# A change to a kernel

A Trainium2 kernel in raw Bass. Each change is traced through the code before it is run; then its result is given, and at the end why.

## The inputs

From the reference program:

~~~python
D_MODEL = 1024
BATCH = 1
SEQ = 1024
DEPTH = 2
A_HEAD_DIM = 64
A_WIDTH = D_MODEL // 2
A_HEADS = A_WIDTH // A_HEAD_DIM
A_DECAY_LORA = 32
A_ICLR_LORA = 32
A_COLS = 4 * A_WIDTH + A_DECAY_LORA + A_ICLR_LORA
A_GN_EPS = 64e-5
B_HEAD_DIM = 64
B_WIDTH = D_MODEL // 2
B_HEADS = B_WIDTH // B_HEAD_DIM
B_KV_HEADS = 2
B_GROUP = B_HEADS // B_KV_HEADS
B_KV_WIDTH = B_KV_HEADS * B_HEAD_DIM
B_COLS = 2 * B_WIDTH + 2 * B_KV_WIDTH
WINDOW = 128
BLOCK = 128
REL_BUCKETS = 32
REL_MAX_DIST = 128
C_KEY_DIM = 128
C_VAL_DIM = 128
C_HEADS = D_MODEL // C_KEY_DIM
C_WIDTH = C_HEADS * C_VAL_DIM
C_COLS = 4 * C_WIDTH
CHUNK = 64
NORM_EPS = 1e-6
NEG_INF = -1e30
kernel_name = 'hybrid_rwkv7_swa_hgrn2_trunk'
_drawn_inputs = setup_inputs
def setup_inputs(seed: int = 0) -> dict:
    key = jax.random.key(seed)
    ks = jax.random.split(key, 23)
    def nrm(k, shape, scale):
        return jax.random.normal(k, shape, jnp.float32) * scale
    def gain(k, n):
        return 1.0 + nrm(k, (n,), 0.05)
    return {
        'x': nrm(ks[0], (BATCH, SEQ, D_MODEL), 1.0),
        'rel_bias_table': nrm(ks[1], (REL_BUCKETS, B_HEADS), 0.5),
        'lower_bounds': nrm(ks[2], (DEPTH, C_HEADS * C_KEY_DIM), 0.1),
        'l0_pre_norm': gain(ks[3], D_MODEL),
        'l0_post_norm': gain(ks[4], D_MODEL),
        'l0_w_in': nrm(ks[5], (D_MODEL, A_COLS + B_COLS), D_MODEL ** -0.5),
        'l0_w_out': nrm(ks[6], (A_WIDTH + B_WIDTH, D_MODEL), (A_WIDTH + B_WIDTH) ** -0.5),
        'a_mu': jax.random.uniform(ks[7], (A_COLS,), jnp.float32),
        'a_w0': jax.random.uniform(ks[8], (A_WIDTH,), jnp.float32, minval=-6.0, maxval=1.0),
        'a_w2': nrm(ks[9], (A_DECAY_LORA, A_WIDTH), 0.1),
        'a_a0': nrm(ks[10], (A_WIDTH,), 0.5),
        'a_a2': nrm(ks[11], (A_ICLR_LORA, A_WIDTH), A_ICLR_LORA ** -0.5),
        'a_k_k': 0.85 + nrm(ks[12], (A_WIDTH,), 0.05),
        'a_k_a': gain(ks[13], A_WIDTH),
        'a_r_k': nrm(ks[14], (A_HEADS, A_HEAD_DIM), 0.1),
        'a_ln_w': gain(ks[15], A_WIDTH),
        'a_ln_b': nrm(ks[16], (A_WIDTH,), 0.01),
        'b_sinks': nrm(ks[17], (B_HEADS,), 1.0),
        'l1_pre_norm': gain(ks[18], D_MODEL),
        'l1_post_norm': gain(ks[19], D_MODEL),
        'l1_w_in': nrm(ks[20], (D_MODEL, C_COLS), D_MODEL ** -0.5),
        'l1_w_out': nrm(ks[21], (C_WIDTH, D_MODEL), C_WIDTH ** -0.5),
        'c_norm_w': gain(ks[22], C_VAL_DIM),
    }
def setup_inputs(seed=0):
    import zlib
    import numpy as np
    out = dict(_drawn_inputs(seed))
    spreads = {}
    factors = {'lower_bounds': 7.187, 'a_ln_b': 6.51, 'b_sinks': 8.0}
    for name, (base, spread) in spreads.items():
        noise = np.random.default_rng([zlib.crc32(name.encode()), seed]).standard_normal(out[name].shape)
        drawn = base * np.exp(spread * noise) if base else spread * noise
        out[name] = __import__('jax').numpy.asarray(drawn.astype(out[name].dtype))
    for name, factor in factors.items():
        out[name] = (out[name] * factor).astype(out[name].dtype)
    return out
~~~

## The kernel

This version passes the check below. Parts that the changes do not touch are left out, as marked.

~~~python
from contextlib import ExitStack
import numpy as np
import concourse.bass as bass
from concourse import mybir
ALU = mybir.AluOpType
ACT = mybir.ActivationFunctionType
AX = mybir.AxisListType
F32 = mybir.dt.float32
F32R = mybir.dt.float32r
P = 128
D = 1024
T = 1024
KT = D // P
HALF = 512
C = 128
NC = T // C
HD = 64
PAIRS = 4
LEVELS = 7
LORA = 64
NORM_EPS = 1e-6
GN_EPS = 64e-5
DECAY = float(np.exp(-0.5))
BUCKETS = 32
A_COLS = 2112
COL_R, COL_K, COL_V, COL_LORA, COL_AG = 0, 512, 1024, 1536, 1600
COL_Q, COL_BK, COL_BV, COL_BG = A_COLS, A_COLS + 512, A_COLS + 640, A_COLS + 768
KV = 2
HEADS_C = 8
NEG = -1e30
SLAB_LORA = 0
SLAB_A = 1
SLAB_V = SLAB_A + 4 * PAIRS
SLAB_B = SLAB_V + 1
SLAB_O0 = SLAB_B + 5 * KV
SLAB_C = SLAB_O0 + 8
SLAB_O1 = SLAB_C + 4 * HEADS_C
SLABS = SLAB_O1 + 8
RAW_KINDS = 11
MU, W0, A0, KK, KA, RK, LNW, LNB = 0, 4, 5, 6, 7, 8, 9, 10
OMU, W0H, A0H, KAH, OKAH = 11, 15, 16, 17, 18
KINDS = 19
PRE0, POST0, PRE1, POST1, LB0, LB1, CN, MUL = 44, 52, 60, 68, 76, 84, 92, 93
ROWS = 94
CI, CO64, CM, CL, CN7 = 0, 128, 256, 768, 896
CONSTS = CN7 + 128 * LEVELS
# ... lines 47 to 60 left out
def bucket_table():
    c = np.zeros((BUCKETS, 768), np.float32)
    half = BUCKETS // 2
    c[:, 384:768] = NEG
    for m in range(128, 256):
        dist = 255 - m
        far = half + int(np.log(np.float32(max(dist, 1)) / half) / np.log(128 / half) * half)
        c[dist if dist < half else min(far, BUCKETS - 1), m] = 1.0
        c[:, 384 + m] = 0.0
    return c
class Steps:
    def __init__(self, eng, sem):
        self.eng, self.sem, self.n, self.i, self.per, self.start = eng, sem, 0, None, 0, 0
    def on(self, ins):
        ins.then_inc(self.sem, 1)
        self.n += 1
    def wait(self):
        self.eng.wait_ge(self.sem, self.n if self.i is None else self.i * self.per + self.n)
    def enter(self, i, per):
        self.i, self.per, self.start = i, per, self.n
    def leave(self, times):
        assert self.n - self.start == self.per, (self.n - self.start, self.per)
        self.n, self.i = self.start + self.per * times, None
def trunk(nc, x, table, lbs, pre0, post0, w_in0, w_out0, mu, w0, w2, a0, a2, k_k, k_a, r_k, ln_w,
          ln_b, sinks, pre1, post1, w_in1, w_out1, c_norm, cst_in, buckets, scratch, out):
    with ExitStack() as ctx:
        def sb(name, shape, dt=F32):
            return ctx.enter_context(nc.sbuf_tensor(name, shape, dt))
        def sem(name):
            return ctx.enter_context(nc.semaphore(name))
        bank = [ctx.enter_context(nc.psum_tensor(f"bank{i}", [P, HALF], F32)) for i in range(8)]
        PJ, SC, ZB, DP, SQ = bank[0:2], bank[2:4], bank[4], bank[5:7], bank[7]
# ... lines 93 to 99 left out
        cst = sb("cst", [P, CONSTS])
        work = sb("work", [P, 9 * T + 64])
        par_raw = sb("par_raw", [ROWS, P])
        par = sb("par", [P, KINDS, 4])
        oth = sb("oth", [P, ROWS - 44])
        lbp = sb("lbp", [P, 6, 8])
        pp = sb("pp", [P, KINDS])
        rms = sb("rms", [P, 16])
        lw = sb("lw", [LORA, HALF])
        lwp = sb("lwp", [LORA, P])
        rkm = sb("rkm", [P, P])
        eps = sb("eps", [P, 4])
        fac = sb("fac", [P, 2, 8])
        sinkb = sb("sinkb", [P, 8])
        tb = sb("tb", [BUCKETS, 8])
        soft = sb("soft", [P, 2, 24])
        lbc = sb("lbc", [P, 2])
        ones_all = sb("ones_all", [P, P])
        reset_c = sb("reset_c", [P, HALF])
        ident = cst[:, CI:CI + P]
        ones64 = cst[:, CO64:CO64 + P]
        own_act, own_dve, own_pool = (sem(f"own_{e}") for e in ("act", "dve", "pool"))
# ... lines 122 to 128 left out
        sc_full = [sem(f"sc_full{i}") for i in range(2)]
# ... lines 130 to 146 left out
        pt_full = [sem(f"pt_full{i}") for i in range(2)]
        pt_copied = [sem(f"pt_copied{i}") for i in range(2)]
        y_hi, y_split, x_again, h_ready, h_hi_ready, h_lo_ready, sq_ready, sq_used, norm_ready, final_ready = (
            sem(n) for n in ("y_hi", "y_split", "x_again", "h_ready", "h_hi_ready", "h_lo_ready", "sq_ready",
                             "sq_used", "norm_ready", "final_ready"))
        xt_full, xt_added, out_full, out_copied, out_done = (
            [sem(f"{n}{i}") for i in range(2)] for n in ("xt_full", "xt_added", "out_full", "out_copied", "out_done"))
        lb_step, lb_exp, lb_ready, ln_ready, gcc_ready, expc_ready, kc_ready, qc_ready = (
            sem(n) for n in ("lb_step", "lb_exp", "lb_ready", "ln_ready", "gcc_ready", "expc_ready", "kc_ready", "qc_ready"))
        tc_ready, inc_full, oc_full, oc_copied, sc_state, osq_ready, orn_ready = (
            sem(n) for n in ("tc_ready", "inc_full", "oc_full", "oc_copied", "sc_state", "osq_ready", "orn_ready"))
        head_done = sem("head_done")
        ysq_ready, ynorm_ready = sem("ysq_ready"), sem("ynorm_ready")
        def phase_end(eng, k):
            eng.drain().then_inc(phase_done, 1)
            eng.wait_ge(phase_done, 5 * (k + 1))
        def buf(n):
            return work[:, 4 * 1032 + n * T:4 * 1032 + (n + 1) * T]
        xt = [zT[:, j, :] for j in range(2)]
        xn = [zT[:, 2 + j, :] for j in range(2)]
# ... lines 167 to 188 left out
        def load_slab(sp, s, slot, uses, src):
            if not (isinstance(s, int) and s < 2):
                sp.wait_ge(w_split, s - 1)
            sp.dma_start(w_raw[:, slot, :, 0:src.shape[-1]], src).then_inc(w_in[slot], 16)
        def split_slab(pool, own, s, slot, uses, n=P):
            pool.wait_ge(w_in[slot], uses * 16 + 16)
            if not (isinstance(s, int) and s < 2):
                pool.wait_ge(proj_full[1], s - 1)
            own.on(nc.gpsimd.tensor_tensor(w_hi[:, slot, :, 0:n], w_raw[:, slot, :, 0:n],
                                           wide(zeros[:, 0:n], KT), ALU.add))
            own.wait()
            nc.gpsimd.tensor_tensor(w_lo[:, slot, :, 0:n], w_raw[:, slot, :, 0:n],
                                    w_hi[:, slot, :, 0:n], ALU.subtract).then_inc(w_split, 1)
        def project(pe, s, slot, m=P):
            pe.wait_ge(w_split, s + 1)
# ... lines 204 to 214 left out
        def columns(w, c0, n=P):
            return w.rearrange("(k p) c -> p k c", p=P)[:, :, c0:c0 + n]
        def columns_at(w, c0, i, step):
            return w.rearrange("(k p) c -> p k c", p=P)[:, :, bass.ds(i * step + c0, P)]
        def at(i, per, n):
            return i * per + n
        zeros = sb("zeros", [P, P])
        def wide(ap, n):
            return ap.rearrange("p (o m) -> p o m", o=1).broadcast_to([ap.shape[0], n, ap.shape[1]])
        def each(ap, n):
            return ap.rearrange("p (m o) -> p m o", o=1).broadcast_to([ap.shape[0], ap.shape[1], n])
        X0 = 8
        def sync_0(sp):
            sp.dma_start(cst[:], cst_in).then_inc(const_in, 16)
            sp.wait_ge(par_zeroed, 1)
            rows = [(0, 12, mu[0:1536]), (12, 4, mu[1600:2112]), (16, 4, w0), (20, 4, a0), (24, 4, k_k),
# ... lines 231 to 238 left out
            for tile in range(NC):
# ... lines 240 to 243 left out
                if tile == 1:
# ... lines 245 to 247 left out
                    sp.dma_start(bk, buckets).then_inc(small_in, 16)
                    sp.dma_start(sinkb[:], sinks.rearrange("(o h) -> o h", o=1).broadcast_to([P, 8])).then_inc(small_in, 16)
            sp.wait_ge(bias_row, 1)
            sp.dma_start(scratch.rearrange("q h m -> h q m"),
                         brow.rearrange("h (o m) -> h o m", o=1).broadcast_to([8, P, 384])).then_inc(scr_out, 16)
            sp.wait_ge(scr_out, 16)
        def pool_0(pool, own):
            nc.gpsimd.memset(par_raw[:], 0.0).then_inc(par_zeroed, 1)
            own.on(nc.gpsimd.memset(zeros[:], 0.0))
            nc.gpsimd.memset(ones_all[:], 1.0)
            for n, v in enumerate((NORM_EPS, GN_EPS, 20 * float(np.log(2.0)), 1.0)):
                ins = nc.gpsimd.memset(eps[:, n:n + 1], v)
            ins.then_inc(eps_ready, 1)
            for tile in range(NC):
                j = tile % 2
                pool.wait_ge(hi_ready, tile + 1)
                nc.gpsimd.tensor_tensor(h_lo[:, :, tile * P:(tile + 1) * P], hf[j],
                                        h_hi[:, :, tile * P:(tile + 1) * P], ALU.subtract).then_inc(lo_ready, 1)
        def tensor_0(pe):
            pe.wait_ge(const_in, 16)
            pe.wait_ge(par_in, 16 * 16)
            nc.tensor.transpose(ZB[:, 0:ROWS], par_raw[:], cst[0:ROWS, CI:CI + ROWS]).then_inc(par_full, 1)
            for tile in range(NC):
                j = tile % 2
                pe.wait_ge(xn_ready, tile + 1)
                for b in range(2):
                    if tile:
                        pe.wait_ge(sc_free[b], tile)
                    for k in range(4):
                        kk = 4 * b + k
                        mm = nc.tensor.transpose(SC[b][:, k * P:(k + 1) * P], xn[j][:, kk * P:(kk + 1) * P], ident)
                    mm.then_inc(sc_full[b], 1)
            pe.wait_ge(small_in, 16 * 5)
            nc.tensor.matmul(DP[0][0:8, 0:384], tb[:], bk[:, 0:384], start=True, stop=True).then_inc(bias_full, 1)
        def scalar_0(act, own):
            act.wait_ge(eps_ready, 1)
            for tile in range(NC):
                j = tile % 2
                act.wait_ge(x_in[j], 16 * (tile // 2 + 1))
                if tile >= 2:
                    act.wait_ge(sc_full[1], tile - 1)
                own.on(nc.scalar.activation(xn[j], xt[j], ACT.Square, accum_out=rms[:, j:j + 1]))
                own.wait()
                own.on(nc.scalar.activation(rms[:, 2 + j:3 + j], rms[:, j:j + 1], ACT.Ln, scale=1.0 / D, bias=eps[:, 0:1]))
                own.wait()
                nc.scalar.activation(rms[:, 4 + j:5 + j], rms[:, 2 + j:3 + j], ACT.Exp, scale=-0.5).then_inc(rstd_ready, 1)
                act.wait_ge(sc_free[1], tile + 1)
                act.wait_ge(sc_free[0], tile + 1)
                nc.scalar.activation(h_hi[:, :, tile * P:(tile + 1) * P], hf[j], ACT.Copy).then_inc(hi_ready, 1)
        def vector_0(dve, own):
# ... lines 298 to 311 left out
            for tile in range(NC):
                j = tile % 2
                dve.wait_ge(rstd_ready, tile + 1)
                nc.vector.tensor_scalar(xn[j], xt[j], rms[:, 4 + j:5 + j], None, ALU.mult).then_inc(xn_ready, 1)
                if tile >= 2:
                    dve.wait_ge(lo_ready, tile - 1)
                for b in range(2):
                    dve.wait_ge(sc_full[b], tile + 1)
                    nc.vector.tensor_tensor(hf[j][:, 4 * b:4 * b + 4, :], SC[b][:].rearrange("p (k t) -> p k t", k=4),
                                            each(oth[:, PRE0 - 44 + 4 * b:PRE0 - 44 + 4 * b + 4], P),
                                            ALU.mult).then_inc(sc_free[b], 1)
            dve.wait_ge(bias_full, 1)
            nc.vector.tensor_tensor(brow, DP[0][0:8, 0:384], bk[0:8, 384:768], ALU.add).then_inc(bias_row, 1)
        def sync_a(sp):
            load_slab(sp, SLAB_LORA, 0, 0, columns(w_in0, COL_LORA, LORA))
            with sp.Fori(0, PAIRS) as i:
                for q, col in enumerate((COL_R, COL_K, COL_V, COL_AG)):
                    load_slab(sp, at(i, 4, SLAB_A + q), (SLAB_A + q) % 2, at(i, 2, (SLAB_A + q) // 2),
                              columns_at(w_in0, col, i, P))
# ... lines 331 to 343 left out
        GROUPS = NC // 2
        def tensor_a(pe):
            project(pe, SLAB_LORA, 0, LORA)
            with pe.Fori(0, PAIRS) as i:
# ... lines 348 to 352 left out
                for r in range(2):
                    for h in range(2):
                        pe.wait_ge(sc_free[h], at(i, 18, use))
                        nc.tensor.matmul(SC[h][:], lwp[32 * r:32 * r + 32, :],
                                         lora[32 * r:32 * r + 32, h * HALF:(h + 1) * HALF],
                                         start=True, stop=True).then_inc(sc_full[h], 1)
                    use += 1
                pe.wait_ge(ksq_ready, at(i, 1, 1))
# ... lines 361 to 657 left out
        SB = X0 + 18 * PAIRS
# ... lines 659 to 666 left out
        GROUPS_B = KV * NC
        sm = soft[:]
        B_SLABS = [("v", 0), ("k", 0), ("q", 0), ("q", 1), ("g", 0), ("g", 1),
                   ("k", 1), ("q", 2), ("q", 3), ("g", 2), ("g", 3)]
        B_FIRST = 6
        def sync_b(sp):
            sp.dma_start(bias[:], bass.AP(scratch.tensor, 127, [[8 * 384 - 1, P], [384, 8], [1, 256]])).then_inc(scr_in, 16)
            for n, (kind, a) in enumerate(B_SLABS):
                s = SLAB_V + n
                if kind == "k":
                    load_slab(sp, s, s % 2, s // 2, columns(w_in0, COL_BK + a * HD, HD))
                    sp.dma_start(w_raw[:, s % 2, :, HD:P], columns(w_in0, COL_BK + a * HD, HD)).then_inc(w_in[s % 2], 16)
                else:
                    load_slab(sp, s, s % 2, s // 2,
                              columns(w_in0, {"v": COL_BV, "q": COL_Q, "g": COL_BG}[kind] + a * P))
        def pool_b(pool, own):
            extra = [0, 0]
            for n, (kind, a) in enumerate(B_SLABS):
                s = SLAB_V + n
                extra[s % 2] += kind == "k"
                split_slab(pool, own, s, s % 2, s // 2 + extra[s % 2])
# ... lines 688 to 737 left out
            def turn(grp):
                pe.wait_ge(o_ready, grp + 1)
                if grp:
                    pe.wait_ge(y_out, grp)
                for qi in range(2):
                    mm = nc.tensor.transpose(ZB[:, qi * P:(qi + 1) * P], ob[:, grp % 2, qi * P:(qi + 1) * P], ident)
                mm.then_inc(ot_full, 1)
# ... lines 745 to 755 left out
            def evacuate(n):
                kind, a = B_SLABS[n]
                dst = {"v": [vch], "k": kd, "q": qb, "g": [yT[:, 4 + m, :] for m in range(4)]}[kind][a]
                for h in range(2):
                    act.wait_ge(proj_full[h], SLAB_V + n + 1)
                    nc.scalar.activation(dst[:, h * HALF:(h + 1) * HALF], PJ[h][:],
                                         ACT.Silu if kind == "g" else ACT.Copy,
                                         scale=HD ** -0.5 if kind == "q" else 1.0).then_inc(proj_free[h], 1)
# ... lines 764 to 770 left out
            def probs(grp):
                n = grp % NC
                lo = P if n == 0 else 0
                v = grp % 2
                act.wait_ge(m_ready, 2 * grp + 2)
                if grp >= 2:
                    act.wait_ge(pt_full[1], grp - 1)
                for h in range(4):
                    nc.scalar.activation(ps[:, v, h, lo:], ps[:, v, h, lo:], ACT.Exp, bias=sm[:, v, 4 + h:5 + h],
                                         accum_out=sm[:, v, 12 + h:13 + h]).then_inc(p_ready, 1)
                nc.scalar.activation(sm[:, v, 16:20], sm[:, v, 8:12], ACT.Exp).then_inc(es_ready, 1)
            def copy_p(grp):
                act.wait_ge(pt_full[1], grp + 1)
                if grp >= 2:
                    act.wait_ge(o_full, grp - 1)
                a = 1 if grp % NC == 0 else 0
                nc.scalar.activation(pt[:, grp % 2, 2:4, a:2, :],
                                     DP[1][:].rearrange("p (h a q) -> p h a q", h=2, a=2)[:, :, a:2, :],
                                     ACT.Copy).then_inc(pt_copied[1], 1)
# ... lines 790 to 796 left out
        def vector_b(dve, own):
            def row_max(grp):
# ... lines 799 to 819 left out
                own.wait()
                nc.vector.tensor_scalar(sm[:, v, 4:8], sm[:, v, 0:4], -1.0, None, ALU.mult).then_inc(m_ready, 1)
                nc.vector.tensor_tensor(sm[:, v, 8:12], sinkb[:, 4 * j:4 * j + 4], sm[:, v, 0:4],
                                        ALU.subtract).then_inc(m_ready, 1)
            def copy_p(grp):
                dve.wait_ge(pt_full[0], grp + 1)
# ... lines 826 to 844 left out
            def gate(grp):
                j, n = grp // NC, grp % NC
                if n == 0:
                    dve.wait_ge(proj_free[1], SLAB_V + (6 if j == 0 else 11))
                    dve.wait_ge(proj_free[0], SLAB_V + (6 if j == 0 else 11))
                dve.wait_ge(ot_full, grp + 1)
                y = yT[:, 4 + 2 * j:6 + 2 * j, n * P:(n + 1) * P]
                nc.vector.tensor_tensor(y, ZB[:, 0:256].rearrange("p (a t) -> p a t", a=2), y, ALU.mult).then_inc(y_out, 1)
            for grp in range(GROUPS_B + 2):
                if grp < GROUPS_B:
# ... lines 855 to 861 left out
        SO = [SB + GROUPS_B, SB + GROUPS_B + 2 + 5 * HEADS_C]
        xin = yT
        def sync_o(sp, layer, w_out):
            base = (SLAB_O0, SLAB_O1)[layer]
            with sp.Fori(0, 4) as i:
                for q in range(2):
                    s = base + q
                    load_slab(sp, at(i, 2, s), s % 2, None, columns_at(w_out, q * P, i, 2 * P))
            if layer == 0:
                sp.wait_ge(y_split, 8)
                for t in range(NC):
                    sp.dma_start(xin[:, t, :], x[t * P:(t + 1) * P, :]).then_inc(x_again, 16)
        def pool_o(pool, own, layer):
            base = (SLAB_O0, SLAB_O1)[layer]
            for k in range(KT):
                pool.wait_ge(y_hi, 8 * layer + k + 1)
                nc.gpsimd.tensor_tensor(h_lo[:, k, :], yT[:, k, :], h_hi[:, k, :], ALU.subtract).then_inc(y_split, 1)
            with pool.Fori(0, 4) as i:
                own.enter(i, 2)
# ... lines 881 to 884 left out
            if layer == 0:
                for k in range(KT):
                    pool.wait_ge(h_hi_ready, k + 1)
                    nc.gpsimd.tensor_tensor(h_lo[:, k, :], h_stage[k % 2], h_hi[:, k, :],
                                            ALU.subtract).then_inc(h_lo_ready, 1)
        h_stage = [work[:, (2 + j) * T:(3 + j) * T] for j in range(2)]
        def tensor_norm(pe, n, first):
            for k in range(KT):
                pe.wait_ge(sq_ready, 8 * n + k + 1)
                for h in range(2):
                    if k == 0:
                        pe.wait_ge(sc_free[h], first)
                    mm = nc.tensor.matmul(SC[h][:], ones_all[:], sqb[k % 2][:, h * HALF:(h + 1) * HALF],
                                          start=k == 0, stop=k == KT - 1)
                    if k == KT - 1:
                        mm.then_inc(sc_full[h], 1)
                    elif h:
                        mm.then_inc(sq_used, 1)
        def scalar_norm(act, own, n, first, src, ready):
# ... lines 904 to 909 left out
            for h in range(2):
                act.wait_ge(sc_full[h], first + 1)
                nc.scalar.activation(rstd[:, h * HALF:(h + 1) * HALF], SC[h][:], ACT.Ln, scale=1.0 / D,
                                     bias=eps[:, 0:1]).then_inc(sc_free[h], 1)
            act.wait_ge(sc_free[0], first + 1)
            act.wait_ge(sc_free[1], first + 1)
            nc.scalar.activation(rstd[:], rstd[:], ACT.Exp, scale=-0.5).then_inc(norm_ready, 1)
        def tensor_o(pe, layer):
            base = (SLAB_O0, SLAB_O1)[layer]
# ... lines 919 to 966 left out
        def vector_o(dve, own, layer):
# ... lines 968 to 980 left out
            for k in range(KT):
# ... lines 982 to 984 left out
                if layer == 0:
                    for h in range(2):
                        dve.wait_ge(xt_full[h], k + 1)
                        nc.vector.tensor_tensor(z[:, k, h * HALF:(h + 1) * HALF], z[:, k, h * HALF:(h + 1) * HALF],
                                                DP[h][:], ALU.add).then_inc(xt_added[h], 1)
                else:
                    nc.vector.tensor_tensor(z[:, k, :], z[:, k, :], zT[:, k, :], ALU.add).then_inc(final_ready, 1)
            if layer == 0:
                dve.wait_ge(norm_ready, 2)
# ... lines 994 to 1005 left out
        def sync_out(sp):
            for t in range(NC):
                sp.wait_ge(out_copied[0], t + 1)
                sp.wait_ge(out_copied[1], t + 1)
                sp.dma_start(out[t * P:(t + 1) * P, :], out_stage[t % 2]).then_inc(out_done[t % 2], 16)
            sp.wait_ge(out_done[0], 16 * NC // 2)
            sp.wait_ge(out_done[1], 16 * NC // 2)
        def cb(n):
            return work[:, n * T:(n + 1) * T]
        qs, vc, og, fc, ec, sp_, gcm, oc = (cb(n) for n in range(8))
        tail = work[:, 8 * T:9 * T]
        tmc = tail[:, 0:512].rearrange("p (j n) -> p j n", j=2)
        stc = tail[:, 512:768].rearrange("p (j n) -> p j n", j=2)
        sc1, sc2 = tail[:, 768:896], tail[:, 896:1024]
        CQ, CG, CF, CV = 0, 3 * D, D, 2 * D
        INC = [SQ, DP[0]]
        SCC = SO[0] + 2
        def sync_c(sp):
            with sp.Fori(0, HEADS_C) as i:
                for q, col in enumerate((CQ, CG, CF, CV)):
                    load_slab(sp, at(i, 4, SLAB_C + q), q % 2, None, columns_at(w_in1, col, i, P))
        def pool_c(pool, own):
            with pool.Fori(0, HEADS_C) as i:
                own.enter(i, 4)
                for q in range(4):
                    split_slab(pool, own, at(i, 4, SLAB_C + q), q % 2, at(i, 2, (SLAB_C + q) // 2 + 1))
                own.leave(HEADS_C)
        def tensor_c(pe):
            with pe.Fori(0, HEADS_C) as i:
# ... lines 1035 to 1037 left out
                pe.wait_ge(qc_ready, at(i, 1, 1))
                pe.wait_ge(proj_free[0], at(i, 4, SLAB_C + 4))
                pe.wait_ge(proj_free[1], at(i, 4, SLAB_C + 4))
                def turn(c):
                    cs = slice(c * C, (c + 1) * C)
                    j = c % 2
                    pe.wait_ge(sc_free[j], at(i, 5, SCC + c // 2))
                    nc.tensor.transpose(SC[j][:, 0:P], vc[:, cs], ident)
                    nc.tensor.transpose(SC[j][:, P:2 * P], fc[:, cs], ident)
                    nc.tensor.matmul(SC[j][0:64, 256:384], fc[:, c * C:c * C + 64], qs[:, cs], start=True, stop=True)
                    nc.tensor.matmul(SC[j][64:128, 320:384], fc[:, c * C + 64:(c + 1) * C],
                                     qs[:, c * C + 64:(c + 1) * C], start=True, stop=True).then_inc(sc_full[j], 1)
                turn(0)
                for c in range(NC):
                    cs = slice(c * C, (c + 1) * C)
                    j = c % 2
                    if c + 1 < NC:
                        turn(c + 1)
                    pe.wait_ge(tc_ready, at(i, NC, c + 1))
                    pe.wait_ge(sc_free[j], at(i, 5, SCC + c // 2 + 1))
                    nc.tensor.matmul(INC[j][:, 0:P], tmc[:, j, P:2 * P], tmc[:, j, 0:P], start=True,
                                     stop=True).then_inc(inc_full, 1)
                    pe.wait_ge(oc_copied, at(i, NC, c + 1))
                    pe.wait_ge(sc_state, at(i, NC, c + 1))
                    nc.tensor.matmul(ZB[:, 0:P], tmc[:, j, 0:P], stc[:, j, :], start=True, stop=False)
                    nc.tensor.matmul(ZB[:, 0:P], sc1, qs[:, cs], start=False, stop=True).then_inc(oc_full, 1)
                pe.wait_ge(osq_ready, at(i, 1, 1))
                for h in range(2):
                    pe.wait_ge(sc_free[h], at(i, 5, SCC + 4))
                    nc.tensor.matmul(SC[h][:], ones_all[:], sp_[:, h * HALF:(h + 1) * HALF], start=True,
                                     stop=True).then_inc(sc_full[h], 1)
        def scalar_c(act, own):
            nc.scalar.activation(eps[:, 3:4], eps[:, 3:4], ACT.Copy).then_inc(oc_copied, 1)
            act.wait_ge(lb_step, 2)
            nc.scalar.activation(lbp[:, 2:4, :], lbp[:, 2:4, :], ACT.Exp).then_inc(lb_exp, 1)
            act.wait_ge(lb_step, 3)
            nc.scalar.activation(lbp[:, 5, :], lbp[:, 5, :], ACT.Ln).then_inc(lb_exp, 1)
            with act.Fori(0, HEADS_C) as i:
# ... lines 1076 to 1081 left out
                act.wait_ge(proj_free[0], at(i, 4, SLAB_C + 3))
                act.wait_ge(proj_free[1], at(i, 4, SLAB_C + 3))
                act.wait_ge(lb_ready, at(i, 1, 1))
                own.on(nc.scalar.activation(ec, fc, ACT.Exp, scale=-1.0))
                own.wait()
                nc.scalar.activation(sp_, ec, ACT.Ln, bias=1.0).then_inc(ln_ready, 1)
                nc.scalar.activation(ec, ec, ACT.Ln, bias=1.0, scale=lbc[:, 0:1]).then_inc(ln_ready, 1)
                act.wait_ge(gcc_ready, at(i, 2, 1))
                nc.scalar.activation(gcm, ec, ACT.Exp).then_inc(expc_ready, 1)
                nc.scalar.activation(fac[:, 1, 0:7], fac[:, 0, 0:7], ACT.Exp).then_inc(expc_ready, 1)
                act.wait_ge(gcc_ready, at(i, 2, 2))
                nc.scalar.activation(fc, fc, ACT.Exp, scale=-1.0, bias=lbc[:, 1:2]).then_inc(kc_ready, 1)
                for c in range(NC):
                    j = c % 2
                    act.wait_ge(sc_full[j], at(i, 5, SCC + c // 2 + 1))
                    nc.scalar.activation(tmc[:, j, :], SC[j][:, 0:256], ACT.Copy).then_inc(tc_ready, 1)
                    act.wait_ge(oc_full, at(i, NC, c + 1))
                    nc.scalar.activation(oc[:, c * C:(c + 1) * C], ZB[:, 0:P], ACT.Copy).then_inc(oc_copied, 1)
                act.wait_ge(oc_copied, at(i, NC, NC + 1))
                nc.scalar.activation(sp_, oc, ACT.Square).then_inc(osq_ready, 1)
                for h in range(2):
                    act.wait_ge(sc_full[h], at(i, 5, SCC + 5))
                    nc.scalar.activation(ec[:, h * HALF:(h + 1) * HALF], SC[h][:], ACT.Ln, scale=1.0 / C,
                                         bias=eps[:, 0:1]).then_inc(sc_free[h], 1)
                act.wait_ge(sc_free[0], at(i, 5, SCC + 5))
                act.wait_ge(sc_free[1], at(i, 5, SCC + 5))
                nc.scalar.activation(ec, ec, ACT.Exp, scale=-0.5).then_inc(orn_ready, 1)
                own.leave(HEADS_C)
        def vector_c(dve, own):
            lb0, lb1 = oth[:, LB0 - 44:LB0 - 36], oth[:, LB1 - 44:LB1 - 36]
            own.on(nc.vector.tensor_tensor(lbp[:, 1, :], lb0, lb1, ALU.max))
            own.wait()
            nc.vector.tensor_tensor(lbp[:, 2, :], lb0, lbp[:, 1, :], ALU.subtract).then_inc(lb_step, 1)
            nc.vector.tensor_tensor(lbp[:, 3, :], lb1, lbp[:, 1, :], ALU.subtract).then_inc(lb_step, 1)
            dve.wait_ge(lb_exp, 1)
            own.on(nc.vector.tensor_tensor(lbp[:, 1, :], lbp[:, 2, :], lbp[:, 3, :], ALU.add))
            own.wait()
            own.on(nc.vector.reciprocal(lbp[:, 1, :], lbp[:, 1, :]))
            own.wait()
            own.on(nc.vector.tensor_tensor(lbp[:, 4, :], lbp[:, 3, :], lbp[:, 1, :], ALU.mult))
            nc.vector.tensor_tensor(lbp[:, 5, :], lbp[:, 2, :], lbp[:, 1, :], ALU.mult).then_inc(lb_step, 1)
            own.on(nc.vector.memset(stc[:], 0.0))
            nc.vector.memset(sc2, 0.0).then_inc(head_done, 1)
            own.on(nc.vector.memset(reset_c[:], 1.0))
            own.wait()
            own.on(nc.vector.memset(reset_c[:].rearrange("p (c t) -> p c t", t=C)[:, :, 0:1], 0.0))
            own.wait()
            dve.wait_ge(lb_exp, 2)
            with dve.Fori(0, HEADS_C) as i:
                own.enter(i, 5 + 15 + 1)
                nc.vector.tensor_scalar(lbc[:, 0:2].rearrange("p (k o) -> p k o", o=1), lbp[:, 4:6, bass.ds(i, 1)], 1.0,
                                        None, ALU.mult).then_inc(lb_ready, 1)
                for h in range(2):
                    dve.wait_ge(proj_full[h], at(i, 4, SLAB_C + 3))
                    nc.vector.tensor_scalar(fc[:, h * HALF:(h + 1) * HALF], PJ[h][:], -43.0, None,
                                            ALU.max).then_inc(proj_free[h], 1)
                for h in range(2):
                    dve.wait_ge(proj_full[h], at(i, 4, SLAB_C + 4))
                    nc.vector.tensor_scalar(vc[:, h * HALF:(h + 1) * HALF], PJ[h][:], 1.0, None,
                                            ALU.mult).then_inc(proj_free[h], 1)
                dve.wait_ge(ln_ready, at(i, 2, 2))
                own.on(nc.vector.tensor_tensor(ec, ec, sp_, ALU.subtract))
                own.on(nc.vector.tensor_tensor(fc, fc, sp_, ALU.add))
                own.wait()
                for h in range(2):
                    own.on(nc.vector.tensor_tensor_scan(gcm[:, h * HALF:(h + 1) * HALF], reset_c[:],
                                                        ec[:, h * HALF:(h + 1) * HALF], 0.0, ALU.mult, ALU.add))
                own.wait()
                g3 = gcm.rearrange("p (c t) -> p c t", c=NC)
                e3 = ec.rearrange("p (c t) -> p c t", c=NC)
                own.on(nc.vector.tensor_tensor(e3, g3, g3[:, :, 63:64].broadcast_to([P, NC, C]), ALU.subtract))
                own.wait()
                nc.vector.tensor_tensor(fac[:, 0, 0:7], e3[:, 0:7, C - 1:C].rearrange("p c o -> p (c o)"),
                                        g3[:, 1:8, 63:64].rearrange("p c o -> p (c o)"), ALU.add).then_inc(gcc_ready, 1)
                nc.vector.tensor_tensor(fc, fc, ec, ALU.add).then_inc(gcc_ready, 1)
                dve.wait_ge(expc_ready, at(i, 2, 1))
                nc.vector.tensor_tensor(qs, qs, gcm, ALU.mult).then_inc(qc_ready, 1)
                nc.vector.memset(sc1, 0.0).then_inc(sc_state, 1)
                for c in range(NC):
                    j = c % 2
                    dve.wait_ge(sc_full[j], at(i, 5, SCC + c // 2 + 1))
                    dve.wait_ge(tc_ready, at(i, NC, c + 1))
                    own.on(nc.vector.tensor_tensor(stc[0:64, j, :], SC[j][0:64, 256:384], cst[0:64, CM + P:CM + 2 * P],
                                                   ALU.mult))
                    nc.vector.tensor_tensor(stc[64:128, j, 64:128], SC[j][64:128, 320:384],
                                            cst[64:128, CM + P + 64:CM + 2 * P], ALU.mult).then_inc(sc_free[j], 1)
                    if c < NC - 1:
                        dve.wait_ge(inc_full, at(i, NC, c + 1))
                        dve.wait_ge(sc_state, at(i, NC, c + 1))
                        own.on(nc.vector.tensor_tensor(sc2, sc1, INC[j][:, 0:P], ALU.add))
                        own.wait()
                        dve.wait_ge(oc_full, at(i, NC, c + 1))
                        nc.vector.tensor_scalar(sc1, sc2, fac[:, 1, c:c + 1], None, ALU.mult).then_inc(sc_state, 1)
                dve.wait_ge(orn_ready, at(i, 1, 1))
                own.on(nc.vector.scalar_tensor_tensor(oc, oc, oth[:, CN - 44:CN - 43], ec, ALU.mult, ALU.mult))
                own.wait()
                nc.vector.tensor_tensor(yT[:, bass.ds(i, 1), :], oc.rearrange("p (o t) -> p o t", o=1),
                                        og.rearrange("p (o t) -> p o t", o=1), ALU.mult).then_inc(head_done, 1)
                own.leave(HEADS_C)
        block = ctx.enter_context(nc.Block())
        @block.sync
        def _(sp):
# ... lines 1184 to 1210 left out
        def _(pe):
            tensor_0(pe)
            phase_end(pe, 0)
            tensor_a(pe)
            phase_end(pe, 1)
            tensor_b(pe)
            phase_end(pe, 2)
            tensor_o(pe, 0)
            phase_end(pe, 3)
            tensor_c(pe)
            phase_end(pe, 4)
            tensor_o(pe, 1)
# ... lines 1223 to 1250 left out
_INS = ["x", "rel_bias_table", "lower_bounds", "l0_pre_norm", "l0_post_norm", "l0_w_in", "l0_w_out",
        "a_mu", "a_w0", "a_w2", "a_a0", "a_a2", "a_k_k", "a_k_a", "a_r_k", "a_ln_w", "a_ln_b", "b_sinks",
        "l1_pre_norm", "l1_post_norm", "l1_w_in", "l1_w_out", "c_norm_w"]
def kernel(**inputs):
# ... lines 1255 to 1261 left out
    args = [nc.dram_tensor(f"in_{name}", a.shape, F32, kind="ExternalInput").ap() for name, a in arrays.items()]
    args.append(nc.dram_tensor("bias_rows", (P, 8, 384), F32).ap())
    out = nc.dram_tensor("out_0", (T, D), F32, kind="ExternalOutput").ap()
# ... lines 1265 to 1268 left out
~~~

## The check

Each version is built for the chip and then run in the instruction-level simulator with its race detector on. The run must end, and the outputs must be finite and agree with the reference within bounds. A version can fail by a data race, a semaphore race, a deadlock, NaN or inf, wrong values, a read of memory that it has not written, or a refusal by the build. The simulator fills memory that was never written with NaN and refuses most reads of bytes that still belong to an earlier tile. The race detector takes semaphore waits and drains, with what follows from them, as order. Queue order serves between TensorE's matmuls and transposes, except in the row-tile case below; on another engine it does not order a compute instruction's write after an earlier compute instruction's read, whatever the distance. It also counts as data races, when nothing orders them, two engines on one PSUM bank and 32-partition quadrant, reads included; two matmuls from different row tiles of one tiling mode into one bank and quadrant; and two Pool instructions in which different Q7 cores both read or both write the same 16 partitions, the cores being counted from each operand's start partition. A wait on an engine's compute instruction covers its earlier compute instructions. Most reads of SBUF or PSUM bytes last written under another tensor's name are refused, padding included.

## Change 1, to the kernel above

~~~diff
--- before.py
+++ after.py
@@ -109,7 +109,9 @@
         lwp = sb("lwp", [LORA, P])
         rkm = sb("rkm", [P, P])
         eps = sb("eps", [P, 4])
-        fac = sb("fac", [P, 2, 8])
+        fac = sb("fac", [P, 2, 16])
+        stc = sb("stc", [P, 2, P])
+        sc2_t = sb("sc2_t", [P, 2, P])
         sinkb = sb("sinkb", [P, 8])
         tb = sb("tb", [BUCKETS, 8])
         soft = sb("soft", [P, 2, 24])
@@ -153,8 +155,9 @@
             [sem(f"{n}{i}") for i in range(2)] for n in ("xt_full", "xt_added", "out_full", "out_copied", "out_done"))
         lb_step, lb_exp, lb_ready, ln_ready, gcc_ready, expc_ready, kc_ready, qc_ready = (
             sem(n) for n in ("lb_step", "lb_exp", "lb_ready", "ln_ready", "gcc_ready", "expc_ready", "kc_ready", "qc_ready"))
-        tc_ready, inc_full, oc_full, oc_copied, sc_state, osq_ready, orn_ready = (
-            sem(n) for n in ("tc_ready", "inc_full", "oc_full", "oc_copied", "sc_state", "osq_ready", "orn_ready"))
+        inc_full = [sem(f"inc_full{i}") for i in range(2)]
+        tc_ready, oc_full, oc_copied, sc_state, osq_ready, orn_ready = (
+            sem(n) for n in ("tc_ready", "oc_full", "oc_copied", "sc_state", "osq_ready", "orn_ready"))
         head_done = sem("head_done")
         ysq_ready, ynorm_ready = sem("ysq_ready"), sem("ynorm_ready")
         def phase_end(eng, k):
@@ -1015,10 +1018,12 @@
         qs, vc, og, fc, ec, sp_, gcm, oc = (cb(n) for n in range(8))
         tail = work[:, 8 * T:9 * T]
         tmc = tail[:, 0:512].rearrange("p (j n) -> p j n", j=2)
-        stc = tail[:, 512:768].rearrange("p (j n) -> p j n", j=2)
-        sc1, sc2 = tail[:, 768:896], tail[:, 896:1024]
+        sst = tail[:, 512:1024].rearrange("p (j n) -> p j n", j=4)
+        sc2 = sc2_t[:, 0, :]
         CQ, CG, CF, CV = 0, 3 * D, D, 2 * D
+        H = C // 2
         INC = [SQ, DP[0]]
+        NS = 2 * NC
         SCC = SO[0] + 2
         def sync_c(sp):
             with sp.Fori(0, HEADS_C) as i:
@@ -1044,9 +1049,11 @@
                     pe.wait_ge(sc_free[j], at(i, 5, SCC + c // 2))
                     nc.tensor.transpose(SC[j][:, 0:P], vc[:, cs], ident)
                     nc.tensor.transpose(SC[j][:, P:2 * P], fc[:, cs], ident)
-                    nc.tensor.matmul(SC[j][0:64, 256:384], fc[:, c * C:c * C + 64], qs[:, cs], start=True, stop=True)
-                    nc.tensor.matmul(SC[j][64:128, 320:384], fc[:, c * C + 64:(c + 1) * C],
-                                     qs[:, c * C + 64:(c + 1) * C], start=True, stop=True).then_inc(sc_full[j], 1)
+                    for b in range(2):
+                        hs = slice(c * C + b * H, c * C + (b + 1) * H)
+                        mm = nc.tensor.matmul(SC[j][b * H:(b + 1) * H, 256 + b * H:256 + (b + 1) * H], fc[:, hs], qs[:, hs],
+                                              start=True, stop=True)
+                    mm.then_inc(sc_full[j], 1)
                 turn(0)
                 for c in range(NC):
                     cs = slice(c * C, (c + 1) * C)
@@ -1055,12 +1062,18 @@
                         turn(c + 1)
                     pe.wait_ge(tc_ready, at(i, NC, c + 1))
                     pe.wait_ge(sc_free[j], at(i, 5, SCC + c // 2 + 1))
-                    nc.tensor.matmul(INC[j][:, 0:P], tmc[:, j, P:2 * P], tmc[:, j, 0:P], start=True,
-                                     stop=True).then_inc(inc_full, 1)
+                    pe.wait_ge(sc_state, at(i, NS, 2 * c + 1))
+                    for b in range(2):
+                        hb = slice(b * H, (b + 1) * H)
+                        nc.tensor.matmul(INC[b][:, 0:P], tmc[hb, j, P:2 * P], tmc[hb, j, 0:P], start=True,
+                                         stop=True).then_inc(inc_full[b], 1)
                     pe.wait_ge(oc_copied, at(i, NC, c + 1))
-                    pe.wait_ge(sc_state, at(i, NC, c + 1))
-                    nc.tensor.matmul(ZB[:, 0:P], tmc[:, j, 0:P], stc[:, j, :], start=True, stop=False)
-                    nc.tensor.matmul(ZB[:, 0:P], sc1, qs[:, cs], start=False, stop=True).then_inc(oc_full, 1)
+                    nc.tensor.matmul(ZB[:, 0:P], tmc[:, j, 0:P], stc[:, j, :], start=True, stop=True)
+                    for b in range(2):
+                        pe.wait_ge(sc_state, at(i, NS, 2 * c + 1 + b))
+                        mm = nc.tensor.matmul(ZB[:, b * H:(b + 1) * H], sst[:, (2 * c + b) % 4, :], qs[:, c * C + b * H:c * C + (b + 1) * H],
+                                              start=False, stop=True, skip_group_check=True)
+                    mm.then_inc(oc_full, 1)
                 pe.wait_ge(osq_ready, at(i, 1, 1))
                 for h in range(2):
                     pe.wait_ge(sc_free[h], at(i, 5, SCC + 4))
@@ -1088,7 +1101,7 @@
                 nc.scalar.activation(ec, ec, ACT.Ln, bias=1.0, scale=lbc[:, 0:1]).then_inc(ln_ready, 1)
                 act.wait_ge(gcc_ready, at(i, 2, 1))
                 nc.scalar.activation(gcm, ec, ACT.Exp).then_inc(expc_ready, 1)
-                nc.scalar.activation(fac[:, 1, 0:7], fac[:, 0, 0:7], ACT.Exp).then_inc(expc_ready, 1)
+                nc.scalar.activation(fac[:, 1, 0:NS - 1], fac[:, 0, 0:NS - 1], ACT.Exp).then_inc(expc_ready, 1)
                 act.wait_ge(gcc_ready, at(i, 2, 2))
                 nc.scalar.activation(fc, fc, ACT.Exp, scale=-1.0, bias=lbc[:, 1:2]).then_inc(kc_ready, 1)
                 for c in range(NC):
@@ -1124,11 +1137,11 @@
             nc.vector.memset(sc2, 0.0).then_inc(head_done, 1)
             own.on(nc.vector.memset(reset_c[:], 1.0))
             own.wait()
-            own.on(nc.vector.memset(reset_c[:].rearrange("p (c t) -> p c t", t=C)[:, :, 0:1], 0.0))
+            own.on(nc.vector.memset(reset_c[:].rearrange("p (c t) -> p c t", t=H)[:, :, 0:1], 0.0))
             own.wait()
             dve.wait_ge(lb_exp, 2)
             with dve.Fori(0, HEADS_C) as i:
-                own.enter(i, 5 + 15 + 1)
+                own.enter(i, 5 + NC + NS - 1 + 1)
                 nc.vector.tensor_scalar(lbc[:, 0:2].rearrange("p (k o) -> p k o", o=1), lbp[:, 4:6, bass.ds(i, 1)], 1.0,
                                         None, ALU.mult).then_inc(lb_ready, 1)
                 for h in range(2):
@@ -1147,31 +1160,38 @@
                     own.on(nc.vector.tensor_tensor_scan(gcm[:, h * HALF:(h + 1) * HALF], reset_c[:],
                                                         ec[:, h * HALF:(h + 1) * HALF], 0.0, ALU.mult, ALU.add))
                 own.wait()
-                g3 = gcm.rearrange("p (c t) -> p c t", c=NC)
-                e3 = ec.rearrange("p (c t) -> p c t", c=NC)
-                own.on(nc.vector.tensor_tensor(e3, g3, g3[:, :, 63:64].broadcast_to([P, NC, C]), ALU.subtract))
-                own.wait()
-                nc.vector.tensor_tensor(fac[:, 0, 0:7], e3[:, 0:7, C - 1:C].rearrange("p c o -> p (c o)"),
-                                        g3[:, 1:8, 63:64].rearrange("p c o -> p (c o)"), ALU.add).then_inc(gcc_ready, 1)
+                g3 = gcm.rearrange("p (c t) -> p c t", c=NS)
+                e3 = ec.rearrange("p (c t) -> p c t", c=NS)
+                mid = H // 2 - 1
+                own.on(nc.vector.tensor_tensor(e3, g3, g3[:, :, mid:mid + 1].broadcast_to([P, NS, H]), ALU.subtract))
+                own.wait()
+                nc.vector.tensor_tensor(fac[:, 0, 0:NS - 1], e3[:, 0:NS - 1, H - 1:H].rearrange("p c o -> p (c o)"),
+                                        g3[:, 1:NS, mid:mid + 1].rearrange("p c o -> p (c o)"),
+                                        ALU.add).then_inc(gcc_ready, 1)
                 nc.vector.tensor_tensor(fc, fc, ec, ALU.add).then_inc(gcc_ready, 1)
                 dve.wait_ge(expc_ready, at(i, 2, 1))
                 nc.vector.tensor_tensor(qs, qs, gcm, ALU.mult).then_inc(qc_ready, 1)
-                nc.vector.memset(sc1, 0.0).then_inc(sc_state, 1)
+                nc.vector.memset(sst[:, 0, :], 0.0).then_inc(sc_state, 1)
                 for c in range(NC):
                     j = c % 2
                     dve.wait_ge(sc_full[j], at(i, 5, SCC + c // 2 + 1))
                     dve.wait_ge(tc_ready, at(i, NC, c + 1))
-                    own.on(nc.vector.tensor_tensor(stc[0:64, j, :], SC[j][0:64, 256:384], cst[0:64, CM + P:CM + 2 * P],
+                    own.on(nc.vector.tensor_tensor(stc[0:64, j, 0:64], SC[j][0:64, 256:320], cst[0:64, CM + P:CM + P + 64],
                                                    ALU.mult))
                     nc.vector.tensor_tensor(stc[64:128, j, 64:128], SC[j][64:128, 320:384],
                                             cst[64:128, CM + P + 64:CM + 2 * P], ALU.mult).then_inc(sc_free[j], 1)
-                    if c < NC - 1:
-                        dve.wait_ge(inc_full, at(i, NC, c + 1))
-                        dve.wait_ge(sc_state, at(i, NC, c + 1))
-                        own.on(nc.vector.tensor_tensor(sc2, sc1, INC[j][:, 0:P], ALU.add))
+                    for b in range(2):
+                        n = 2 * c + b
+                        if n == NS - 1:
+                            break
+                        dve.wait_ge(inc_full[b], at(i, NC, c + 1))
+                        own.on(nc.vector.tensor_scalar(sc2_t[:, b, :], INC[b][:, 0:P], fac[:, 1, n:n + 1], None, ALU.mult))
                         own.wait()
-                        dve.wait_ge(oc_full, at(i, NC, c + 1))
-                        nc.vector.tensor_scalar(sc1, sc2, fac[:, 1, c:c + 1], None, ALU.mult).then_inc(sc_state, 1)
+                        dve.wait_ge(sc_state, at(i, NS, n + 1))
+                        if c:
+                            dve.wait_ge(oc_full, at(i, NC, c))
+                        nc.vector.scalar_tensor_tensor(sst[:, (n + 1) % 4, :], sst[:, n % 4, :], fac[:, 1, n:n + 1], sc2_t[:, b, :], ALU.mult,
+                                                       ALU.add).then_inc(sc_state, 1)
                 dve.wait_ge(orn_ready, at(i, 1, 1))
                 own.on(nc.vector.scalar_tensor_tensor(oc, oc, oth[:, CN - 44:CN - 43], ec, ALU.mult, ALU.mult))
                 own.wait()
~~~

### Trace

1. The hunks in order.
 - Allocation: `fac` becomes [P,2,16]; `stc` and `sc2_t` become tensors of their own, [P,2,P] each.
 - Semaphores: `inc_full` becomes two.
 - Aliases: `sst` is four 128-column slots in `tail` 512:1024; `sc2` is `sc2_t[:, 0, :]`; `H`=64, `NS`=16.
 - PE `turn`: scores become two 64x64 diagonal blocks in SC[j].
 - PE loop: INC split by token half into INC[0]=SQ and INC[1]=DP[0]; ZB gets one full matmul and two state matmuls.
 - ACT: `fac` exp over 15 columns.
 - DVE: reset every 64, count 5+NC+NS-1+1, 16-way views, new state recurrence.

2. Storage. `stc` and `sc2_t` add 2048 bytes per partition and `fac` adds 64. Many allocations are left out, so the total cannot be formed. `stc` is wholly zeroed by `memset(stc[:], 0.0)` under its own name; later code writes only [0:64, 0:64] and [64:128, 64:128], so the off-diagonal blocks stay 0. `sst` slot 0 gets the per-head memset, and slots 1 to 3 are written at n=0,1,2 before PE reads them.

3. Is the arithmetic still the same recurrence? With the reset every 64, gcm restarts per half chunk; `e3` is g minus g at index 31. `fac[:,0,n]` is e at column 63 of half n plus g at 31 of half n+1, for n=0..14: widths 15, 15, 15. The old state was (S+INC)*f; the new is S*f + (INC*f). Each token half sees earlier halves through slot n, including the first half of its own chunk through slot 2c+1, so dropping the off-diagonal score block is right. The mask blocks used are both diagonal 64x64 blocks. Exponents span shorter distances than before, so overflow is less likely.

4. SC writes. c=0: b=0 writes SC[0][0:64, 256:320], b=1 writes SC[0][64:128, 320:384], contracting 128 partitions. DVE now reads exactly those, so no unwritten PSUM is read. Both have one row tile and different column quadrants; nothing accumulates there, so cleared bits are harmless. `sc_full[j]` sits on the last.

5. INC row tiles. `tmc[hb, ...]` starts at partitions 0 and 64 with K=64, M=128: two row tiles. The Trainium skill's PSUM page says two row tiles may not write one bank at once. Here b selects the bank, so row tile 0 always writes SQ and row tile 64 always DP[0]. Both operands start at the same partition.

6. Can PE overwrite INC while DVE reads it? `sc_state` per head: 1 from the memset, then n+2 after trip n, ending at 16=NS. PE at c waits for 2c+1, which is the increment of n=2c-1, after both reads of chunk c-1. c=1: 3, after n=0 and n=1. c=7: 15. Next head c=0 waits for 16i+1, whose memset follows `orn_ready`. INC[1] at c=7 is written but unread; the next write comes from the same row tile, and the chain through oc_full and ACT orders it as well. DVE's read of SQ during PE's write of DP[0] touches another bank.

7. `inc_full[b]` gets 8 per head, and DVE waits for 8i+c+1; b=1 at c=7 is merely not waited on. Counts stay aligned.

8. ZB. The first matmul starts and sets bits on all 128 columns and four quadrants. The two state matmuls have `start=False` and add over 0:64 and 64:128. By the PSUM page, a matmul without first_mm adds where the bit is set, so sums are right despite the earlier `stop=True`; `skip_group_check=True` is given. The bank is reused after `oc_copied` 8i+c+1, where the one initial increment from `eps` makes c copies the requirement.

9. Does the loop block? PE at c=0: turn(0), turn(1), INC, ZB, state slot 0, then waits for sc_state 2. DVE n=0 needs inc_full[0]=1, sc_state 1 and no oc_full: it runs and gives 2. n=1 gives 3. c=3: DVE n=6 needs oc_full 3, chunks 0 to 2; PE needs sc_state 8 from n=6 before chunk 3's oc_full. No loop. c=7: n=14 gives 16, PE's b=1 waits for 16. ACT's tc_ready for c+1 needs oc_full c+1, which needs only DVE trip n=2c.

10. Is a state slot overwritten while PE reads it? Trip n replaces the state n-3. n=2c replaces 2c-3 (chunk c-2), n=2c+1 replaces 2c-2 (chunk c-1). Wait `oc_full` c covers chunks through c-1. Example n=3: writes slot 0, last state 0, chunk 0, and oc_full 1 was waited for. For c=0, slots 1 and 2 were last read in the previous head, finished before `orn_ready`. On DVE itself, `sc_state` n+1 completes the preceding trip, so reads and writes of slots are ordered.

11. `sc2_t[:, b]` at n was read by trip n-2. At n-1 DVE had waited for sc_state n, which is trip n-2's increment. Across heads, n=14 is covered by PE's wait for 16 and then oc_full and `orn_ready`. The read after the tensor_scalar follows `own.wait()`. The first memset of `sc2` precedes own waits on later DVE instructions.

12. Removed waits: DVE no longer waits for chunk c's oc_full before using `fac[:, 1, n]`, and only `expc_ready` 1 is explicit. Does the fac exp race? DVE has waited for `tc_ready` 8i+c+1, a later ACT instruction than the exp, and a wait covers earlier ones. Closed.

13. `stc[:, j]` reuse at c+2: DVE waits for tc_ready c+3, issued by ACT after oc_full c+2, hence after PE's read at c (and c+1). `tmc` reuse by ACT follows the same oc_full, which covers both INC matmuls. SC[j] reuse is through `sc_free`, itself after tc_ready.

14. `own` count: 2 + 2 scans + 1 = 5; 8 mask products; 15 scalings; 1 final: 29 = 5+8+16-1+1. The assertion holds. Operands: tensor_scalar has one PSUM input with an SBUF scalar; scalar_tensor_tensor is all SBUF from partition 0.

15. Left out: lines 1035-1037 and 1076-1081, and layer-A uses of `fac` or of names `H`, `NS`; the verdict does not rest on them.

16. No fault survived. The riskiest access is DVE's rewrite of `sst[:, (n + 1) % 4, :]` while PE may read older slots, closed by `dve.wait_ge(oc_full, at(i, NC, c))`. The residual risk is SBUF space and unseen uses. The forecast is a pass.

Verdict before the run: it passes the check (chance of passing: 84 in 100).

### Result

The version passed the check.

## Why change 1 passed

A near version failed with a data race:

~~~text
RaceCondition: Single-core race (core 0)
WRITE(sc2_t) without proper synchronization with prior op READ(sc2_t) which is DVE instruction #759, but this WRITE is only synchronized with DVE instructions through #758.
[cut]
~~~

From that version to this one:

~~~diff
--- before.py
+++ after.py
@@ -111,5 +111,6 @@
         eps = sb("eps", [P, 4])
         fac = sb("fac", [P, 2, 16])
-        sc2_t = sb("sc2_t", [P, P])
+        stc = sb("stc", [P, 2, P])
+        sc2_t = sb("sc2_t", [P, 2, P])
         sinkb = sb("sinkb", [P, 8])
         tb = sb("tb", [BUCKETS, 8])
@@ -1018,7 +1019,6 @@
         tail = work[:, 8 * T:9 * T]
         tmc = tail[:, 0:512].rearrange("p (j n) -> p j n", j=2)
-        stc = tail[:, 512:768].rearrange("p (j n) -> p j n", j=2)
-        sst = tail[:, 768:1024].rearrange("p (j n) -> p j n", j=2)
-        sc2 = sc2_t[:]
+        sst = tail[:, 512:1024].rearrange("p (j n) -> p j n", j=4)
+        sc2 = sc2_t[:, 0, :]
         CQ, CG, CF, CV = 0, 3 * D, D, 2 * D
         H = C // 2
@@ -1072,5 +1072,5 @@
                     for b in range(2):
                         pe.wait_ge(sc_state, at(i, NS, 2 * c + 1 + b))
-                        mm = nc.tensor.matmul(ZB[:, b * H:(b + 1) * H], sst[:, b, :], qs[:, c * C + b * H:c * C + (b + 1) * H],
+                        mm = nc.tensor.matmul(ZB[:, b * H:(b + 1) * H], sst[:, (2 * c + b) % 4, :], qs[:, c * C + b * H:c * C + (b + 1) * H],
                                               start=False, stop=True, skip_group_check=True)
                     mm.then_inc(oc_full, 1)
@@ -1186,10 +1186,10 @@
                             break
                         dve.wait_ge(inc_full[b], at(i, NC, c + 1))
-                        own.on(nc.vector.tensor_scalar(sc2, INC[b][:, 0:P], fac[:, 1, n:n + 1], None, ALU.mult))
+                        own.on(nc.vector.tensor_scalar(sc2_t[:, b, :], INC[b][:, 0:P], fac[:, 1, n:n + 1], None, ALU.mult))
                         own.wait()
                         dve.wait_ge(sc_state, at(i, NS, n + 1))
                         if c:
                             dve.wait_ge(oc_full, at(i, NC, c))
-                        nc.vector.scalar_tensor_tensor(sst[:, 1 - b, :], sst[:, b, :], fac[:, 1, n:n + 1], sc2, ALU.mult,
+                        nc.vector.scalar_tensor_tensor(sst[:, (n + 1) % 4, :], sst[:, n % 4, :], fac[:, 1, n:n + 1], sc2_t[:, b, :], ALU.mult,
                                                        ALU.add).then_inc(sc_state, 1)
                 dve.wait_ge(orn_ready, at(i, 1, 1))
~~~

The tightest place is the scratch for the scaled increment. Trip n writes `sc2_t[:, b, :]` before its own `dve.wait_ge(sc_state, at(i, NS, n + 1))`, so that wait comes too late for the write. Two halves make it safe: the previous reader of the half is trip n-2, whose `scalar_tensor_tensor` brings `sc_state` to n within the head. Trip n-1 already waited for n.

The near version had one `sc2_t` of [P, P], so the previous reader was trip n-1, signalled by n+1. On even trips `inc_full[0]` closes this by chance: PE waits for 2c+1, which is trip 2c-1's increment, before issuing. On odd trips `inc_full[1]` brings nothing newer, so trip 2c's read is not ordered before the write. The message fits: #759 is likely that `scalar_tensor_tensor`, and #758 the `tensor_scalar` covered by `own.wait()`. The rule comes from the check: off TensorE, queue order does not place a write after an earlier read.

The near `sst` had two slots, so trip 2c+1 replaced state 2c, which PE reads in chunk c, behind a wait for oc_full c only. That second race is not run. Four slots put the replaced state three back, inside `dve.wait_ge(oc_full, at(i, NC, c))`.

On a chip. No chip run of this version is shown, and a pass in the simulator leaves that open.

The trace in hindsight. The forecast was right. Step 11 decided it: trip n-2 is the previous reader of `sc2_t[:, b]`, and trip n-1 waited for `sc_state` n. Step 10 does the same for `sst`: trip n replaces state n-3, and `oc_full` c covers chunks through c-1. Step 14's count recounts to 29.



The pass settles the open doubts of steps 2 and 15, SBUF space and the unseen uses, for the build and simulator. Step 16 called the `sst` rewrite the riskiest; the near run's message names `sc2_t`, which step 11 had closed.

To carry over. When a pipelined recurrence on VectorE reuses a scratch tile, find the semaphore value that marks the last reader's completion and check that a wait for it precedes the next write. Do this for odd and even trips separately, since another engine's wait may cover only one of them.
